# A change to a kernel

A Trainium2 kernel in Tile. Each change is traced through the code before it is run; then its result is given, and at the end why.

## The inputs

From the reference program:

~~~python
D_MODEL = 2048
BATCH = 1
SEQ = 256
DEPTH = 1
DEC_BATCH = 1
DEC_SEQ = 64
PAST_LEN = 128
CHUNK = 64
Q_BLOCK = 128
EPS = 1e-6
NEG = -1e30
N_BRANCH = 4
BRANCH_W = D_MODEL // 4
HEAD_D = 64
H_A = BRANCH_W // HEAD_D
H_B = BRANCH_W // HEAD_D
N_PREV_CHUNKS = 8
B_REACH = N_PREV_CHUNKS * CHUNK
REL_CLIP = 256
H_C = BRANCH_W // (2 * HEAD_D)
T5_BUCKETS = 32
T5_MAX_DIST = 512
H_D = BRANCH_W // HEAD_D
MLA_NOPE = 64
MLA_ROPE = 32
MLA_V = 64
Q_LORA = 3 * D_MODEL // 16
KV_LORA = D_MODEL // 16
ROPE_THETA = 10000.0
MLA_SCALE = (MLA_NOPE + MLA_ROPE) ** -0.5
IN_WIDTHS = (3 * BRANCH_W, 3 * BRANCH_W, 3 * BRANCH_W, Q_LORA + KV_LORA + MLA_ROPE,
             N_BRANCH * BRANCH_W, N_BRANCH * D_MODEL)
D_IN = sum(IN_WIDTHS)
SPLIT_POINTS = tuple(int(c) for c in np.cumsum(IN_WIDTHS)[:-1])
kernel_name = 'hybrid_streaming_encoder_step'
_first_inputs = setup_inputs
_narrow_inputs = setup_inputs
~~~

The reference program's inputs, by name, type and shape:

~~~text
x_prompt: float32 [1, 256, 2048]
x_sample: float32 [1, 64, 2048]
cache_sb_k: float32 [1, 1, 128, 8, 64]
cache_sb_v: float32 [1, 1, 128, 8, 64]
cache_band_k: float32 [1, 1, 128, 8, 64]
cache_band_v: float32 [1, 1, 128, 8, 64]
cache_diff_k: float32 [1, 1, 128, 4, 2, 64]
cache_diff_v: float32 [1, 1, 128, 4, 128]
cache_mla_ckv: float32 [1, 1, 128, 128]
cache_mla_krope: float32 [1, 1, 128, 32]
norm_pre: float32 [1, 2048]
norm_post: float32 [1, 2048]
w_in: float32 [1, 2048, 15392]
band_bias: float32 [1, 513, 8]
t5_table: float32 [32, 4]
diff_lambda: float32 [1, 4, 64]
diff_subln: float32 [1, 128]
mla_q_norm: float32 [1, 384]
mla_w_q_up: float32 [1, 384, 768]
mla_kv_norm: float32 [1, 128]
mla_w_kv_up: float32 [1, 128, 1024]
w_branch: float32 [1, 4, 512, 2048]
w_out: float32 [1, 2048, 2048]
~~~

## The kernel

This version passes the check below. Parts that the changes do not touch are left out, as marked.

~~~python
import math
from contextlib import ExitStack
import numpy as np
import concourse.bass as bass
import concourse.tile as tile
from concourse import mybir
from concourse._compat import with_exitstack
F32 = mybir.dt.float32
F32R = mybir.dt.float32r
AF = mybir.ActivationFunctionType
OP = mybir.AluOpType
AX = mybir.AxisListType
D = 2048
KC = D // 128
SP = 256
SS = 64
T = SP + SS
PAST = 128
EPS = 1e-6
NEG = -1e30
DIN = 15392
COL_A, COL_B, COL_C, COL_D, COL_G, COL_M = 0, 1536, 3072, 4608, 5152, 7200
MLA_SCALE = 96.0 ** -0.5
LAM_INIT = 0.8 - 0.6 * math.exp(-0.0)
NCP = 192
C_TRI, C_MD, C_MS, C_CS, C_OH = 0, 128, 384, 512, 832
NCE = 1216
def make_consts():
# ... lines 29 to 44 left out
    cq = np.concatenate([np.tile(cos, (8, 1)), np.tile(sin, (8, 1))], axis=1).astype(np.float32)
# ... lines 46 to 53 left out
def hybrid_streaming_kernel(ctx, tc, ins, outs):
    nc = tc.nc
    ctx.enter_context(tc.manual_schedule())
    PSUM = bass.MemoryType.PSUM
    def flat(ap, spec):
        return ap.rearrange(spec)
# ... lines 60 to 69 left out
    def rows(ap):
        names = "l b s" + "".join(" d%d" % i for i in range(len(ap.shape) - 3))
        tail = " ".join("d%d" % i for i in range(len(ap.shape) - 3))
        return ap.rearrange(f"{names} -> (l b s) ({tail})")
    O = {k: v if len(v.shape) == 2 else rows(v) for k, v in outs.items() if k not in ("xp", "xs")}
    CKT = {"A": ins["sb_k_t"], "B": ins["band_k_t"], "C": ins["diff_k_t"]}
    CV = {"A": rows(ins["cache_sb_v"]), "B": rows(ins["cache_band_v"]), "C": rows(ins["cache_diff_v"])}
    OUTK = {"A": "o_sb_k_t", "B": "o_band_k_t", "C": "o_diff_k_t"}
    OUTV = {"A": ("sb_v_p", "sb_v_s"), "B": ("band_v_p", "band_v_s"), "C": ("diff_v_p", "diff_v_s")}
    cpool = ctx.enter_context(tc.tile_pool(name="cpool", bufs=1))
    wpool = ctx.enter_context(tc.tile_pool(name="wpool", bufs=1))
    xpool = ctx.enter_context(tc.tile_pool(name="xpool", bufs=1))
    sgpool = ctx.enter_context(tc.tile_pool(name="sgpool", bufs=1))
    dpool = ctx.enter_context(tc.tile_pool(name="dpool", bufs=1, space=bass.MemoryType.DRAM))
    psm = ctx.enter_context(tc.tile_pool(name="psm", bufs=2, space=PSUM))
    psa = ctx.enter_context(tc.tile_pool(name="psa", bufs=4, space=PSUM))
    turn = [0]
    def new_pm():
        turn[0] ^= 1
        return psm.tile([128, 2, 512], F32, name="pm", tag=f"pm{turn[0]}", bufs=1)
    def spare_pm():
        return psm.tile([128, 2, 512], F32, name="sp", tag=f"pm{turn[0] ^ 1}", bufs=1)
    def att():
        return psa.tile([128, 512], F32, name="att", tag="att", bufs=4)
    ppool_ctx = ExitStack()
    ppool = ppool_ctx.enter_context(tc.tile_pool(name="ppool", bufs=1))
    xf = ppool.tile([128, KC, T + 1], F32, name="xf")
    xsq = ppool.tile([128, KC, T], F32, name="xsq")
    cp = cpool.tile([128, NCP], F32, name="cp")
    ident, sel = cp[:, 0:128], cp[:, 128:192]
    wkr = ppool.tile([128, KC, 32], F32, name="wkr")
    nrm = cpool.tile([128, 24], F32, name="nrm")
    npost = nrm[:, 0:16]
    def load_x(a, b, q=nc.sync, r=slice(0, 128)):
        q.dma_start(xf[r, a:b, :], ins["x_t"][r, a:b, :])
    eps = cpool.tile([128, 1], F32, name="eps")
    nc.gpsimd.memset(eps, EPS)
    warm = cpool.tile([128, 1], F32, name="warm")
    ones = cpool.tile([128, 128], F32, name="ones")
    nc.gpsimd.memset(ones, 1.0)
    spin = spare_pm()[:, 0]
    for _ in range(8):
        nc.tensor.matmul(spin[:, 0:128], ones, ones, start=True, stop=True)
    xhi = xpool.tile([128, KC, T], F32R, name="xhi", tag="xhi")
    xlo = xpool.tile([128, KC, T], F32R, name="xlo", tag="xlo")
    gate = xpool.tile([128, 4, 4, T], F32, name="gate", tag="gate")
    rstat = cpool.tile([128, 8], F32, name="rstat")
    rbc = cpool.tile([128, 2, T], F32, name="rbc")
    def rb(n, i=0, rows=slice(0, 128), cols=slice(0, T)):
        w = cols.stop - cols.start
        r = rbc[rows, i:i + 1, cols]
        return r[:, 0] if n == 1 else r.to_broadcast([rows.stop - rows.start, n, w])
    def scaled(out, ps, n, i=0, rows=slice(0, 128), cols=slice(0, T)):
        nc.vector.tensor_tensor(out, ps, rb(n, i, rows, cols), op=OP.mult)
    NRAW, NHL = 4, 4
    units = []
    def std_unit(src, kn, cols, mm, post=None):
        units.append(dict(src=src, kn=kn, cols=cols, mm=mm, post=post))
    def emit_load(u):
        load_part(nc.sync, u, 0, u["kn"])
    def load_part(q, u, k0, k1, c0=0, c1=None, r=slice(0, 128)):
        kn, c = u["kn"], u["cols"]
        if "raw" not in u:
            u["raw"] = wpool.tile([128, 1024], F32, name="raw", tag="raw", bufs=NRAW)
        raw = u["raw"][:, :kn * c].rearrange("p (k c) -> p k c", k=kn)
        src = u["src"].rearrange("(k p) c -> p k c", p=128)
        q.dma_start(raw[r, k0:k1, c0:c1], src[r, k0:k1, c0:c1])
    def hi_part(u, a, b):
        if "hi" not in u:
            u["hi"] = wpool.tile([128, 1024], F32R, name="whi", tag="whi", bufs=NHL)
            u["lo"] = wpool.tile([128, 1024], F32R, name="wlo", tag="wlo", bufs=NHL)
        nc.scalar.activation(u["hi"][:, a:b], u["raw"][:, a:b], AF.Copy)
    def lo_part(u, a, b):
        nc.vector.tensor_tensor(u["lo"][:, a:b], u["raw"][:, a:b], u["hi"][:, a:b].bitcast(F32), op=OP.subtract)
    def emit_split(u):
        n = u["kn"] * u["cols"]
        hi = wpool.tile([128, 1024], F32R, name="whi", tag="whi", bufs=NHL)
        raw = u["raw"][:, :n]
        lo = wpool.tile([128, 1024], F32R, name="wlo", tag="wlo", bufs=NHL)
        h, l = hi[:, :n], lo[:, :n]
        if u.get("perm"):
            raw = raw.rearrange("p (h t c) -> p t h c", t=2, c=64)
            h = h.rearrange("p (t h c) -> p t h c", t=2, c=64)
            l = l.rearrange("p (t h c) -> p t h c", t=2, c=64)
        nc.scalar.activation(h, raw, AF.Copy)
        nc.vector.tensor_tensor(l, raw, h.bitcast(F32), op=OP.subtract)
        u["hi"], u["lo"] = hi, lo
    def mm3(out, wh, wl, xh, xl, first, last):
        nc.tensor.matmul(out, wh, xh, start=first, stop=False)
        nc.tensor.matmul(out, wh, xl, start=False, stop=False)
        nc.tensor.matmul(out, wl, xh, start=False, stop=last)
    def group(wsrc, r0, c0, KN, xh, xl, post, x0=0, pers=4, cols=256):
        box = {}
        assert pers * cols == 1024
        def mk(j):
            def mm(u):
                if j == 0:
                    box["ps"] = new_pm()
                ps = box["ps"]
                h = u["hi"].rearrange("p (k c) -> p k c", c=cols)
                l = u["lo"].rearrange("p (k c) -> p k c", c=cols)
                for kk in range(pers):
                    k = j * pers + kk
                    for m in range(cols // 128):
                        mm3(ps[:, m, :T], h[:, kk, m * 128:(m + 1) * 128], l[:, kk, m * 128:(m + 1) * 128],
                            xh()[:, x0 + k, :], xl()[:, x0 + k, :], k == 0, k == KN - 1)
            return mm
        for j in range(KN // pers):
            last = j == KN // pers - 1
            std_unit(wsrc[r0 + j * pers * 128:r0 + (j + 1) * pers * 128, c0:c0 + cols], pers, cols, mk(j),
                     (lambda: post(box["ps"])) if last else None)
            units[-1]["left"] = KN // pers - 1 - j if j else 0
    XH, XL = (lambda: xhi), (lambda: xlo)
    def win(c0, post):
        group(w_in, 0, c0, KC, XH, XL, post)
    later = []
    slot = [0]
    def step(gens, active=None):
        for g in list(gens if active is None else gens[:active]):
            if g[1] > slot[0]:
                continue
            try:
                w = next(g[0])
                g[1] = slot[0] + (w or 1)
            except StopIteration:
                gens.remove(g)
    def spare_ok(most):
        return slot[0] >= len(units) or 0 < units[slot[0]].get("left", 0) <= most
    def pair(*gens):
        live = [dict(gen=g, due=0, bar=None) for g in gens]
# ... lines 200 to 221 left out
        def append(self, g):
            super().append([g, 0])
    light, heavy = Queue(), Queue()
    def defer(fn, n=2):
        later.append([slot[0] + n, fn])
    def run_background():
        for e in list(later):
            if e[0] <= slot[0]:
                later.remove(e)
                e[1]()
        step(light)
        if slot[0] >= M["last_q"]:
            step(heavy, 1)
    R = {}
    p1_ctx = ExitStack()
    def open_phase1():
        p1 = p1_ctx.enter_context(tc.tile_pool(name="p1", bufs=1))
        R["p1"] = p1
        ce = p1.tile([128, C_OH], F32, name="ce")
        nc.scalar.dma_start(ce, ins["ce"][:, 0:C_OH])
        oh = p1.tile([128, 384], F32, name="oh", tag="bp", bufs=2)
        nc.scalar.dma_start(oh, ins["ce"][:, C_OH:NCE])
        R["oh"] = oh
        R["ce"] = ce
        cq = p1.tile([128, 2, T], F32, name="cq", tag="vt", bufs=1)
        nc.scalar.dma_start(cq, ins["cq"].rearrange("p (o t) -> p o t", o=2))
        R["cq"] = cq
        R["trr"] = p1.tile([128, 256], F32R, name="trr")
        mdz = p1.tile([128, 256], F32, name="mdz")
        nc.gpsimd.memset(mdz, 0.0)
        nc.gpsimd.memset(mdz[0:64, 192:256], NEG)
        R["mdz"] = mdz
        sm = p1.tile([128, 64], F32, name="smallp")
        R["sm"] = sm
        nc.gpsimd.tensor_copy(sm[:, 0:5], nrm[:, 16:21])
        dl = ins["diff_lambda"].rearrange("l i d -> (l i d)")
        lv = p1.tile([128, 256], F32, name="lv", tag="lv")
        nc.scalar.dma_start(lv, bass.AP(tensor=dl.tensor, offset=dl.offset, ap=[[0, 128], [1, 256]]))
        R["lv"] = lv
        tab = p1.tile([128, 4], F32, name="tab")
        nc.gpsimd.memset(tab, 0.0)
        nc.scalar.dma_start(tab[0:32, :], ins["t5_table"])
        R["tab"] = tab
        scr = dpool.tile([128, 12, 384], F32, name="scr")
        R["scr"] = scr
        bb = ins["bb"]
        nc.scalar.dma_start(scr[:, 0:8, :], bass.AP(tensor=bb.tensor, offset=bb.offset,
                                                    ap=[[0, 128], [384, 8], [1, 384]]))
    def setup_small():
        yield 6
        sm, p1 = R["sm"], R["p1"]
        lv = R["lv"].rearrange("p (a b d) -> p a b d", a=2, b=2)
        pr = p1.tile([128, 2, 64], F32, name="lvp", tag="lvp")
        nc.vector.tensor_tensor(pr, lv[:, :, 0, :], lv[:, :, 1, :], op=OP.mult)
        nc.vector.tensor_reduce(sm[:, 8:10], pr, axis=AX.X, op=OP.add)
        nc.scalar.activation(sm[:, 10:12], sm[:, 8:10], AF.Exp)
        nc.vector.tensor_tensor(sm[:, 12:13], sm[:, 11:12], sm[:, 10:11], op=OP.subtract)
        nc.vector.tensor_scalar(sm[:, 13:14], sm[:, 12:13], -LAM_INIT, None, op0=OP.add)
        nc.vector.memset(sm[:, 14:15], 1.0)
        nc.vector.tensor_copy(sm[64:128, 14:15], sm[64:128, 13:14])
        nc.vector.tensor_scalar(sm[:, 15:16], sm[:, 4:5], 1.0 - LAM_INIT, None, op0=OP.mult)
        nc.scalar.activation(R["trr"][:, 0:128], R["ce"][:, C_TRI:C_TRI + 128], AF.Copy)
        nc.scalar.activation(R["trr"][:, 128:256], ones, AF.Copy)
        yield
        ps = att()
        nc.tensor.matmul(ps[0:4, :384], R["tab"], R["oh"], start=True, stop=True)
        t5 = p1.tile([4, 384], F32, name="t5", tag="t0", bufs=2)
        nc.vector.tensor_copy(t5, ps[0:4, :384])
        t5d = dpool.tile([4, 384], F32, name="t5d")
        nc.gpsimd.dma_start(t5d, t5)
        t = t5d[0]
        nc.gpsimd.dma_start(R["scr"][:, 8:12, :], bass.AP(tensor=t.tensor, offset=t.offset,
                                                          ap=[[0, 128], [384, 4], [1, 384]]))
    def toeplitz(dst, h, c0, n, r=128):
        s = R["scr"][0, h]
        nc.gpsimd.dma_start(dst, bass.AP(tensor=s.tensor, offset=s.offset + 127 + c0,
                                         ap=[[12 * 384 - 1, r], [1, n]]))
    def load_bias(heads):
        p1 = R["p1"]
        bp = p1.tile([128, 2, 256], F32, name="bp", tag="bp", bufs=2)
        bs = p1.tile([128, 192], F32, name="bs", tag="bs", bufs=2)
# ... lines 303 to 311 left out
    def copy_on(i, out, in_):
        if i % 2 == 0:
            nc.vector.tensor_copy(out, in_)
        else:
            nc.scalar.activation(out, in_, AF.Copy)
    def qblk(q, p):
        return q[:, p, 256:384]
    def softmax_front(S, SSp, bias, bsamp, scale, z, mx, st):
        for j in range(2):
            b = bias[j]
            nc.vector.tensor_tensor_reduce(z[:, j * 384:j * 384 + 128], S[j][:, 0:128], b[:, 128:256], scale, -3e38,
                                           OP.add, OP.max, mx[:, 2 * j:2 * j + 1])
            nc.vector.tensor_tensor_reduce(z[:, j * 384 + 128:j * 384 + 384], S[j][:, 128:384], b, scale, -3e38,
                                           OP.add, OP.max, mx[:, 2 * j + 1:2 * j + 2])
        SSp, zs = SSp
        nc.vector.tensor_tensor_reduce(zs, SSp, bsamp, scale, -3e38, OP.add, OP.max, mx[:, 4:5])
        nc.vector.tensor_scalar(mx[:, 5:10], mx[:, 0:5], -1.0, None, op0=OP.mult)
        for c, (a, b) in enumerate(BLK):
            nc.scalar.activation(z[:, a:b], z[:, a:b], AF.Exp, bias=mx[:, 5 + c:6 + c], accum_out=st[:, c:c + 1])
    BLK = ((0, 128), (128, 384), (384, 512), (512, 768), (768, 960))
    def pv64(z, v, vc, n, p):
        o = att()
        for blk, (a, b), first in ((0, (0, 256), True), (1, (128, 256), False), (2, (256, 320), True),
                                   (3, (256, 320), False)):
            for j in range(2):
                nc.tensor.matmul(o[64 * j:64 * j + 64, a:b], v[:, blk, vc + 64 * j:vc + 64 * j + 64], z[j][blk],
                                 start=first, stop=not first)
        put(n, p, o[:, :T])
    done = {}
    def put(n, m, o):
        if done.get(("g", n, m)):
            nc.vector.tensor_tensor(gate[:, n, m, :], o, gate[:, n, m, :], op=OP.mult)
        else:
            nc.scalar.activation(gate[:, n, m, :], o, AF.Copy)
        done[("o", n, m)] = True
    def gate_post(n, m0):
        def post(ps):
            s = R["p1"].tile([128, 2, T], F32, name="sg1", tag="vt", bufs=1)
# ... lines 350 to 367 left out
    def transposes_pt(z, p):
        p1 = R["p1"]
        zt = p1.tile([128, 1024], F32, name="zt", tag="t1", bufs=2)
# ... lines 371 to 374 left out
        else:
            tps = [att(), att()]
            ts = att()[:, 0:256].rearrange("p (a c) -> p a c", a=2)
        for j, tp in enumerate(tps):
            for b in range(3):
                nc.tensor.transpose(tp[:, b * 128:(b + 1) * 128], z[:, j * 384 + b * 128:j * 384 + (b + 1) * 128], ident)
        nc.tensor.transpose(ts[:, 0], z[:, 832:960], ident)
        nc.tensor.transpose(ts[:, 1], z[:, 768:896], ident)
        for j, tp in enumerate(tps):
            copy_on(j, zt[:, j * 384:(j + 1) * 384], tp[:, :384])
        copy_on(1, zt[:, 768:1024].rearrange("p (a c) -> p a c", a=2), ts)
        return zt
    def attn_softmax(kind, n, hf, p, q, k, v, bias_heads=None):
        p1 = R["p1"]
        if kind == "D":
            yield 2
        if bias_heads is not None:
            bp, bsamp = load_bias(bias_heads)
            bias = [bp[:, 0], bp[:, 1 if len(bias_heads) > 1 else 0]]
        else:
            bias = [R["mdz"]] * 2
            bsamp = R["mdz"][:, 0:192]
        z = p1.tile([128, 1024], F32, name="z", tag="t0", bufs=2)
        mx = p1.tile([128, 16], F32, name="mx", tag="mx", bufs=4)
        st = p1.tile([128, 16], F32, name="st", tag="st", bufs=4)
        yield 0, 1
        if p == 0:
            sp = spare_pm()
            S = [sp[:, 0], sp[:, 1]]
        else:
            S = [att(), att()]
        if kind == "D":
            for j in range(2):
                qh = q[:, 2 * p + j, :]
                nc.tensor.matmul(S[j][:, 0:128], qh[:, 0:128], k[:, j, 0:128], start=True, stop=True)
                nc.tensor.matmul(S[j][:, 128:384], qh[:, 128:256], k[:, j, 0:256], start=True, stop=True)
            scale = MLA_SCALE
        else:
            for a, n_k in ((0, 128), (128, 256)):
                for j in range(2):
                    r = slice(64 * j, 64 * j + 64)
                    nc.tensor.matmul(S[j][:, a:a + n_k], q[r, p, a:a + 128], k[r, p, 0:n_k], start=True, stop=True)
            scale = 1.0
        yield 0, 0
# ... lines 419 to 455 left out
        zt = p1.tile([128, 1024], F32, name="zt", tag="t1", bufs=2)
# ... lines 457 to 471 left out
        oc = p1.tile([128, 2, T], F32, name="oc", tag="t2", bufs=2)
# ... lines 473 to 479 left out
    def rnorm(r, sq, n):
        ps = att()
        nc.tensor.matmul(ps[:, :T], ones, sq, start=True, stop=True)
        nc.scalar.activation(r, ps[:, :T], AF.Sqrt, bias=eps, scale=1.0 / n)
        nc.vector.reciprocal(r, r)
    def rnorm_front(sq, n):
        ps = att()
        rs = R["p1"].tile([128, 8], F32, name="rs", tag="rs", bufs=4)
        for t, a in enumerate((0, 128, 192)):
            nc.tensor.matmul(ps[:, 2 * t:2 * t + 2], sq[:, a:a + 128], ones[:, 0:2], start=True, stop=True)
        nc.scalar.activation(rs[:, 0:6], ps[:, 0:6], AF.Sqrt, bias=eps, scale=1.0 / n)
        nc.vector.reciprocal(rs[:, 0:6], rs[:, 0:6])
        return rs
    def rnorm_back(rs):
        ps = att()
        for t, a in enumerate((0, 128, 192)):
            nc.tensor.transpose(ps[:, a:a + 128], rs[:, 2 * t:2 * t + 1].to_broadcast([128, 128]), ident)
        return ps[:, :T]
    def attn_stick(n, hf, p, q, k, v):
        p1 = R["p1"]
        t0 = p1.tile([128, 1024], F32, name="a0", tag="t0", bufs=2)
        t1 = p1.tile([128, 1024], F32, name="a1", tag="t1", bufs=2)
        t2 = p1.tile([128, 1024], F32, name="a2", tag="t2", bufs=2)
        yield 0, 1
        if p == 0:
            sp = spare_pm()
            S = [sp[:, 0], sp[:, 1], sp[:, :, 384:512]]
        else:
            S = [att(), att(), None]
        for kb, a, b in ((0, 0, 256), (128, 256, 384)):
            for j in range(2):
                r = slice(64 * j, 64 * j + 64)
                nc.tensor.matmul(S[j][:, a:b], k[r, p, kb:kb + 128], q[r, p, kb:256], start=True, stop=True)
        yield 0, 0
        if p:
            S[2] = att()[:, 0:256].rearrange("p (a c) -> p a c", a=2)
        nc.tensor.matmul(S[2][:, 0], k[:, p, 256:384], qblk(q, p), start=True, stop=True)
        nc.tensor.matmul(S[2][:, 1], k[:, p, 320:448], qblk(q, p), start=True, stop=True)
        def into(t):
            pr = t[:, 0:768].rearrange("p (b j c) -> p j b c", b=3, j=2)
            return [(pr[:, j], S[j][:, 0:384].rearrange("p (b c) -> p b c", b=3)) for j in range(2)] + [
                (t[:, 768:1024].rearrange("p (a c) -> p a c", a=2), S[2])]
        for (o2, s), (o1, _) in zip(into(t2), into(t1)):
            nc.scalar.activation(o2, s, AF.Relu)
            nc.scalar.activation(o1, s, AF.Relu, scale=-1.0)
        yield 1
        nc.vector.tensor_tensor(t0, t1, t2, op=OP.add)
        nc.scalar.preload_act_table_set("natural_log_exp_and_others")
        nc.scalar.activation(t0, t0, AF.Exp, scale=-1.0)
        nc.scalar.activation(t0, t0, AF.Ln, bias=1.0)
        yield 3
        nc.vector.tensor_tensor(t2, t2, t0, op=OP.add)
        nc.vector.tensor_tensor(t1, t1, t0, op=OP.add)
        def mask(t):
            md = R["ce"][:, C_MD:C_MD + 384]
            for a, b in ((0, 256), (512, 896)):
                nc.vector.tensor_tensor(t[:, a:b], t[:, a:b], md[:, 0:b - a], op=OP.mult)
        mask(t2)
        yield 1
        while M.get("split"):
            yield 1
        M["split"] = True
        parts = ((0, 512), (512, 1024))
        hl = [[sgpool.tile([128, b - a], F32R, name=nm, tag="sg", bufs=4) for a, b in parts] for nm in ("lh", "ll")]
        for h, (a, b) in zip(hl[0], parts):
            nc.scalar.activation(h, t2[:, a:b], AF.Copy)
        yield 1
        for h, l, (a, b) in zip(*hl, parts):
            nc.vector.tensor_tensor(l, t2[:, a:b], h.bitcast(F32), op=OP.subtract)
        yield 2
        L = [att(), att()]
        tri, one = R["trr"][:, 0:128], R["trr"][:, 128:256]
        for g in range(2):
            for i, h in enumerate(hl):
                nc.tensor.matmul(L[g], tri, h[g], start=i == 0, stop=False)
        for i, h in enumerate(hl):
            nc.tensor.matmul(L[0][:, 256:512], one, h[1][:, 0:256], start=False, stop=i == 1)
            nc.tensor.matmul(L[1][:, 384:512], one, h[1][:, 256:384], start=False, stop=i == 1)
        M["split"] = False
        for s, (a, b) in zip(L, parts):
            nc.vector.tensor_tensor(t1[:, a:b], t1[:, a:b], s, op=OP.add)
        nc.scalar.activation(t1, t1, AF.Exp, scale=-1.0)
        yield 3
        mask(t1)
        yield 2, 0
        both = t1[:, 0:512].rearrange("p (b j c) -> p j b c", b=2, j=2)
        pv64([(both[:, j], t1[:, 512 + 128 * j:640 + 128 * j], t1[:, 896 + 64 * j:960 + 64 * j],
               t1[:, 768 + 64 * j:832 + 64 * j]) for j in range(2)], v, p * 128, n, 2 * hf + p)
    def half_branch(kind, n, hf, col):
        H = {}
        def post_q(ps):
            p1 = R["p1"]
            q = p1.tile([128, 2, 384], F32, name="q", tag="q", bufs=3)
            scaled(q[:, :, 0:256], ps[:, :, 0:256], 2, 1, cols=slice(0, 256))
            for j in range(2):
                mine, other = slice(64 * j, 64 * j + 64), slice(64 - 64 * j, 128 - 64 * j)
                to = slice(256 + 64 * j, 320 + 64 * j)
                nc.gpsimd.memset(q[other, :, to], 0.0)
                scaled(q[mine, :, to], ps[mine, :, 256:320], 2, 1, mine, slice(256, 320))
            H["q"] = q
        def post_k(ps):
            p1 = R["p1"]
            k = p1.tile([128, 2, 448], F32, name="k", tag="k", bufs=5)
            H["k"] = k
            scaled(k[:, :, 0:320], ps[:, :, :T], 2)
            f = slice(hf * 256, hf * 256 + 256)
            nc.gpsimd.dma_start(k[:, :, 320:448], CKT[kind][f, :].rearrange("(a p) t -> p a t", p=128))
            defer(lambda: nc.sync.dma_start(O[OUTK[kind]][f, :].rearrange("(a p) t -> p a t", p=128), k[:, :, 0:320]))
        def post_v(ps):
            p1 = R["p1"]
            vt = p1.tile([128, 2, T], F32, name="vt", tag="vt", bufs=1)
            nc.scalar.activation(vt, ps[:, :, :T], AF.Copy)
            v = p1.tile([128, 4, 256], F32, name="v", tag="v", bufs=3)
            H["v"] = v
            nc.gpsimd.memset(v[64:128, 3, :], 0.0)
            nc.gpsimd.dma_start(v[:, 2, :], CV[kind][:, hf * 256:hf * 256 + 256])
            light.append(v_prep(vt))
        def v_prep(vt):
            v = H["v"]
            yield 2
            tp = att()
            for b in range(2):
                for p in range(2):
                    nc.tensor.transpose(tp[:, b * 256 + p * 128:b * 256 + p * 128 + 128], vt[:, p, b * 128:(b + 1) * 128],
                                        ident)
            ts = att()
            for p in range(2):
                nc.tensor.transpose(ts[0:64, p * 128:(p + 1) * 128], vt[:, p, 256:320], ident)
            for b in range(2):
                nc.scalar.activation(v[:, b, :], tp[:, b * 256:(b + 1) * 256], AF.Copy, scale=rstat[:, 2 * b:2 * b + 1])
            nc.scalar.activation(v[0:64, 3, :], ts[0:64, 0:256], AF.Copy, scale=rstat[0:64, 4:5])
            c0 = hf * 256
            def store():
                nc.sync.dma_start(O[OUTV[kind][0]][:, c0:c0 + 256].rearrange("(t p) c -> p t c", p=128), v[:, 0:2, :])
                r0 = 64 if kind == "B" else 0
                nc.sync.dma_start(O[OUTV[kind][1]][r0:r0 + 64, c0:c0 + 256], v[0:64, 3, :])
            defer(store)
            if kind == "A":
                gens = [attn_stick(n, hf, p, H["q"], H["k"], v) for p in range(2)]
            else:
                heads = [[4 * hf + 2 * p, 4 * hf + 2 * p + 1] if kind == "B" else [8 + 2 * hf + p] for p in range(2)]
                gens = [attn_softmax(kind, n, hf, p, H["q"], H["k"], v, heads[p]) for p in range(2)]
            heavy.append(pair(*gens))
        return [lambda: win(col + hf * 256, post_q), lambda: win(col + 512 + hf * 256, post_k),
                lambda: win(col + 1024 + hf * 256, post_v)]
    M = {}
    def post_d1(ps):
        p1 = R["p1"]
        M["qd"] = p1.tile([128, 3, T], F32, name="qd", tag="t0", bufs=2)
        M["kvd"] = p1.tile([128, 3, T], F32, name="kvd", tag="t1", bufs=2)
        scaled(M["kvd"][:, 0, :], ps[1][:, :T], 1)
        scaled(M["qd"][:, 2, :], ps[0][:, :T], 1)
        nc.scalar.activation(M["kvd"][:, 1, :], M["kvd"][:, 0, :], AF.Square)
        M["pc"] = p1.tile([128, 128], F32, name="pc", tag="pc")
        nc.gpsimd.dma_start(M["pc"], ins["ckv_t"])
        M["kr"] = sgpool.tile([96, 448], F32, name="kr", tag="sg", bufs=4)
        nc.gpsimd.dma_start(M["kr"][64:96, T:448], ins["krope_t"])
        light.append(kv_norm())
    def kv_norm():
        p1 = R["p1"]
# ... lines 640 to 645 left out
        M["ch"] = sgpool.tile([128, 448], F32R, name="ch", tag="sg", bufs=4)
        M["cl"] = sgpool.tile([128, 448], F32R, name="cl", tag="sg", bufs=4)
# ... lines 648 to 652 left out
    def post_d0(ps):
        p1 = R["p1"]
        qd = M["qd"]
        scaled(qd[:, 0:2, :], ps[:, :, :T], 2)
        sq = p1.tile([128, 3, T], F32, name="sq", tag="t2", bufs=2)
        nc.scalar.activation(sq, qd, AF.Square)
        for k in (1, 2):
            nc.gpsimd.tensor_tensor(sq[:, 0, :], sq[:, 0, :], sq[:, k, :], op=OP.add)
        M["sq"] = sq
        light.append(q_norm())
    def q_norm():
        p1 = R["p1"]
# ... lines 665 to 669 left out
        M["qh"] = p1.tile([128, 3, T], F32R, name="qh", tag="t1", bufs=2)
        M["ql"] = p1.tile([128, 3, T], F32R, name="ql", tag="t2", bufs=2)
# ... lines 672 to 676 left out
    def krope_mm():
        M["krp"] = att()
        for k in range(KC):
            c = slice(32 * (k % 4), 32 * (k % 4) + 32)
            nc.tensor.matmul(M["krp"][c, :T], wkr[:, k, :], xf[:, k, :T], start=k < 4, stop=k >= KC - 4)
    def krope():
        p1, ce, kr = R["p1"], R["ce"], M["kr"]
        ka = p1.tile([128, 2, T], F32, name="ka", tag="t0", bufs=2)
# ... lines 685 to 692 left out
        kz = p1.tile([128, 2, 448], F32, name="kz", tag="t2", bufs=2)
# ... lines 694 to 700 left out
    def kv_unit(hf):
        def mm(u):
            p1 = R["p1"]
            h, l = u["hi"], u["lo"]
            ch, cl = M["ch"], M["cl"]
            ps = new_pm()
            for i in range(2):
                a = i * 128
                mm3(ps[:, i, :448], h[:, a:a + 128], l[:, a:a + 128], ch, cl, True, True)
            v = p1.tile([128, 4, 256], F32, name="v", tag="v", bufs=3)
            M["v", hf] = v
            nc.gpsimd.memset(v[64:128, 3, :], 0.0)
            pv = [att(), att()]
            TT = ((0, 128, 0), (128, 128, 1), (320, 128, 2), (256, 64, 3))
            for t, (a, n, blk) in enumerate(TT):
                mm3(pv[t // 2][:n, (t % 2) * 256:(t % 2) * 256 + 256], ch[:, a:a + n], cl[:, a:a + n], h[:, 256:512],
                    l[:, 256:512], True, True)
            nc.scalar.activation(v[:, 0:2, :], pv[0].rearrange("p (a c) -> p a c", a=2), AF.Copy)
            for i in range(2):
                k = p1.tile([128, 2, 448], F32, name="kd", tag="k", bufs=5)
                M["k", 2 * hf + i] = k
                nc.vector.tensor_copy(k[0:64, 0, :], ps[0:64, i, :448])
                nc.scalar.activation(k[0:64, 1, :], ps[64:128, i, :448], AF.Copy)
            nc.vector.tensor_copy(v[:, 2, :], pv[1][:, 0:256])
            nc.vector.tensor_copy(v[0:64, 3, :], pv[1][0:64, 256:512])
            for i in range(2):
                nc.vector.tensor_copy(M["k", 2 * hf + i][64:128], M["kz"][64:128])
        units.append(dict(src=w_kvup[:, hf * 512:(hf + 1) * 512], kn=1, cols=512, mm=mm, post=None, perm=True))
    def q_unit(u0):
        box = {}
        def mm(u):
            h = u["hi"][:, :768].rearrange("p (k c) -> p k c", c=256)
            l = u["lo"][:, :768].rearrange("p (k c) -> p k c", c=256)
            ps = new_pm()
            box["ps"] = ps
            for j in range(2):
                for k in range(3):
                    mm3(ps[:, j, :T], h[:, k, j * 128:(j + 1) * 128], l[:, k, j * 128:(j + 1) * 128],
                        M["qh"][:, k, :], M["ql"][:, k, :], k == 0, k == 2)
        def post_rope():
            p1, ps = R["p1"], box["ps"]
            cos, sin = R["cq"][:, 0, :], R["cq"][:, 1, :]
            x1, x2 = ps[:, 0, :T], ps[:, 1, :T]
            t = p1.tile([128, 3, T], F32, name="rq", tag="t0", bufs=2)
            nc.vector.tensor_tensor(t[:, 0, :], x1, cos, op=OP.mult)
            nc.vector.tensor_tensor(t[:, 2, :], x2, sin, op=OP.mult)
            nc.vector.tensor_tensor(t[:, 0, :], t[:, 0, :], t[:, 2, :], op=OP.subtract)
            nc.vector.tensor_tensor(t[:, 1, :], x2, cos, op=OP.mult)
            nc.vector.tensor_tensor(t[:, 2, :], x1, sin, op=OP.mult)
            nc.vector.tensor_tensor(t[:, 1, :], t[:, 1, :], t[:, 2, :], op=OP.add)
            for g in range(2):
                q = p1.tile([128, 4, T], F32, name="qm", tag="q", bufs=3)
                M["q", g] = q
                for i in range(2):
                    m = 32 * (2 * g + i)
                    for o in range(2):
                        nc.gpsimd.tensor_copy(q[64 + 32 * o:96 + 32 * o, 2 * i:2 * i + 2, :],
                                              t[m:m + 32, o:o + 1, :].to_broadcast([32, 2, T]))
        def post_nope():
            ps, g = box["ps"], u0 - 1
            q = M["q", g]
            for j in range(2):
                nc.scalar.activation(q[0:64, j:4:2, :], ps[64 * j:64 * j + 64, :, :T], AF.Copy)
            heavy.append(pair(*(attn_softmax("D", 3, g, p % 2, q, M["k", p], M["v", g])
                                for p in (2 * g, 2 * g + 1))))
        units.append(dict(src=w_qup[:, u0 * 256:(u0 + 1) * 256], kn=3, cols=256, mm=mm,
                          post=post_nope if u0 else post_rope))
    def d_units():
        box = []
        def mk(j):
            def mm(u):
# ... lines 772 to 775 left out
                for kk in range(2):
# ... lines 777 to 784 left out
                    for i, m in todo:
                        w, x = wx[i]
                        nc.tensor.matmul((box[0][:, m] if m < 2 else box[1][m - 2])[:, :T], w[:, kk, m * 128:(m + 1) * 128], x[:, k, :],
                                         start=k == 0 and i == 0, stop=k == KC - 1 and i == 2)
                if j == 7:
                    krope_mm()
            return mm
        def post():
            post_d1(box[1])
            post_d0(box[0])
            light.append(krope())
        for j in range(8):
            std_unit(w_in[j * 256:(j + 1) * 256, COL_D:COL_D + 512], 2, 512, mk(j), post if j == 7 else None)
    d_units()
    def gates(n, m):
        win(COL_G + n * 512 + m * 256, gate_post(n, 2 * m))
    aq, ak, av = half_branch("A", 0, 0, COL_A)
    aq()
    ak()
    kv_unit(0)
    kv_unit(1)
    q_unit(0)
    av()
    q_unit(1)
    gates(3, 0)
    q_unit(2)
    M["last_q"] = len(units)
    for n, m in ((3, 1), (0, 0), (0, 1)):
        gates(n, m)
    for f in (half_branch("A", 0, 1, COL_A) + half_branch("B", 1, 0, COL_B) + half_branch("B", 1, 1, COL_B) +
              half_branch("C", 2, 0, COL_C)):
        f()
    gates(1, 0)
    for f in half_branch("C", 2, 1, COL_C):
        f()
    gates(1, 1)
    for m in range(2):
        gates(2, m)
    n_phase1 = len(units)
    P2 = {}
    p2_ctx = ExitStack()
    SG = {}
    def merge_post(n):
        def post(ps):
            s = sgpool.tile([128, 2, T], F32, name="sg", tag="sg", bufs=4)
            scaled(s, ps[:, :, :T], 2)
            nc.scalar.activation(s, s, AF.Sigmoid)
            SG[n] = s
        return post
    def open_phase2():
        while light or heavy or later:
            slot[0] += 1
            run_background()
        p1_ctx.close()
        pool = p2_ctx.enter_context(tc.tile_pool(name="p2", bufs=1))
        P2["ghi"] = pool.tile([128, 16, T], F32R, name="ghi")
        P2["glo"] = pool.tile([128, 16, T], F32R, name="glo")
        P2["yhi"] = pool.tile([128, 16, T], F32R, name="yhi")
        P2["ylo"] = pool.tile([128, 16, T], F32R, name="ylo")
        P2["pool"] = pool
    def split_gated(n):
        def fn():
            g = gate[:, n]
            h, l = P2["ghi"][:, 4 * n:4 * n + 4, :], P2["glo"][:, 4 * n:4 * n + 4, :]
            for m in range(4):
                nc.scalar.activation(h[:, m], g[:, m], AF.Copy)
                nc.vector.tensor_tensor(l[:, m], g[:, m], h[:, m].bitcast(F32), op=OP.subtract)
        return fn
    def branch_post(i, n, dp):
        def post(ps):
            if "scr" not in P2:
                P2["scr"] = xpool.tile([128, 4936], F32, name="scr2", tag="gate")
                P2["n"] = 0
            scr = P2["scr"]
            def part(c):
                return scr[:, 2048 + c * 640:2688 + c * 640].rearrange("p (a t) -> p a t", a=2)
# ... lines 861 to 874 left out
    GH, GL = (lambda: P2["ghi"]), (lambda: P2["glo"])
# ... lines 876 to 878 left out
        def branch(i, n):
            group(w_br, n * 512, dp * 256, 4, GH, GL, branch_post(i, n, dp), x0=4 * n)
# ... lines 881 to 892 left out
    E = {}
    def open_phase3():
        ytp = xpool.tile([128, 2, D], F32, name="ytp", tag="xhi")
        xrp = xpool.tile([128, 2, D], F32, name="xrp", tag="xlo")
# ... lines 897 to 905 left out
        npb = P2["pool"].tile([128, 256], F32, name="npb")
# ... lines 907 to 911 left out
    def out_post(e, n):
        def post(ps):
            sq = P2["scr"][:, 2048 + (e // 2 % 2) * 640:2688 + (e // 2 % 2) * 640].rearrange("p (a t) -> p a t", a=2)
            yg = sgpool.tile([128, 2, T], F32, name="yg", tag="sg", bufs=4)
            nc.scalar.activation(sq, ps[:, 0:n, :T], AF.Square)
            for i in range(n):
                nc.scalar.activation(yg[:, i, :], ps[:, i, :T], AF.Copy, scale=npost[:, e + i:e + i + 1])
            if e == 0:
                nc.vector.tensor_tensor(E["acc"], sq[:, 0, :], sq[:, 1, :], op=OP.add)
            else:
                for i in range(n):
                    nc.vector.tensor_tensor(E["acc"], E["acc"], sq[:, i, :], op=OP.add)
            if e == 12:
                nc.scalar.activation(E["fin"][:, 6:7], eps, AF.Sqrt)
                light.append(stat_acc())
            def tr():
                for t in range(2):
                    tp = att()
                    for i in range(n):
                        nc.tensor.transpose(tp[:, i * 128:(i + 1) * 128], yg[:, i, t * 128:(t + 1) * 128], ident)
                    nc.scalar.activation(E["y"][:, t, e * 128:(e + n) * 128], tp[:, 0:n * 128], AF.Copy)
                tp = att()
                for i in range(n):
                    nc.tensor.transpose(tp[0:64, i * 128:(i + 1) * 128], yg[:, i, 256:320], ident)
                r, c = (0, e) if e < 8 else (64, e - 8)
                nc.scalar.activation(E["ys"][r:r + 64, c * 128:(c + n) * 128], tp[0:64, 0:n * 128], AF.Copy)
            def gen():
                yield
                tr()
            light.append(gen())
        return post
    def stat_acc():
        yield 2
        ps = att()
        for t in range(2):
            nc.tensor.matmul(ps[:, 2 * t:2 * t + 2], E["acc"][:, t * 128:(t + 1) * 128], ones[:, 0:2],
                             start=True, stop=True)
        for h in range(2):
            nc.tensor.matmul(ps[64 * h:64 * h + 64, 4:6], E["acc"][:, 256:320], ones[:, 0:2], start=True, stop=True)
        nc.vector.tensor_scalar(E["fin"][:, 0:6], ps[:, 0:6], 1.0 / D, EPS, op0=OP.mult, op1=OP.add)
    def last_group(c0):
        us = []
        def tile_mm(t, j, ps):
            h, l = (us[j][k].rearrange("p (k c) -> p k c", c=256) for k in ("hi", "lo"))
            for kk in range(4):
                k = 4 * j + kk
                yh, yl = (P2["y" + n][:, k, 128 * t:128 * t + 128] if t < 2 else P2["g" + n][:, k, 0:128]
                          for n in ("hi", "lo"))
                nc.tensor.matmul(ps, yh, h[:, kk, :], start=k == 0, stop=False)
                nc.tensor.matmul(ps, yh, l[:, kk, :], start=False, stop=False)
                nc.tensor.matmul(ps, yl, h[:, kk, :], start=False, stop=k == KC - 1)
        def finish(t, ps):
            r, s = rstat[:, t:t + 1], rstat[:, 4 + t:5 + t]
            nc.scalar.activation(P2["scr"][:, 2048:2304], ps, AF.Square, accum_out=s)
            nc.scalar.activation(r, s, AF.Sqrt, bias=E["fin"][:, 2 * t:2 * t + 1], scale=1.0 / D)
            y, x = (E["y"][:, t], E["x"][:, t]) if t < 2 else (E["ys"], E["xs"])
            w = 0 if t < 2 else 64
            nc.vector.tensor_tensor(y[w:128, y.shape[1] - 256:], ps[w:128], E["npb"][w:128], op=OP.mult)
            nc.vector.reciprocal(r, r)
            for a in range(0, y.shape[1], 512):
                z = y[:, a:a + 512]
                nc.vector.scalar_tensor_tensor(z, z, r, x[:, a:a + 512], op0=OP.mult, op1=OP.add)
                if t < 2:
                    nc.sync.dma_start(o_xp[t * 128:(t + 1) * 128, a:a + 512], z)
                else:
                    for h, q in ((0, nc.sync), (1, nc.scalar)):
                        q.dma_start(o_xs[:, h * 1024 + a:h * 1024 + a + 512], z[64 * h:64 * h + 64])
        def new_ps():
            return new_pm()[:, 0, 0:256]
        def mk(j):
            def mm(u):
                us.append(u)
                if j == 0:
                    E["ps"] = new_ps()
                tile_mm(0, j, E["ps"])
            return mm
        def post():
            finish(0, E["ps"])
            for t in (1, 2):
                ps = new_ps()
                for j in range(4):
                    tile_mm(t, j, ps)
                finish(t, ps)
        for j in range(4):
            std_unit(w_out[j * 512:(j + 1) * 512, c0:c0 + 256], 4, 256, mk(j), post if j == 3 else None)
    YH, YL = (lambda: P2["yhi"]), (lambda: P2["ylo"])
    pre[len(units)] = [open_phase3]
    for g in range(7):
        group(w_out, 0, g * 256, KC, YH, YL, out_post(2 * g, 2))
    last_group(D - 256)
    FIRST = 8
    for q, r in ((nc.sync, slice(0, 64)), (nc.scalar, slice(64, 128))):
        load_x(0, 1, q, r)
        load_part(q, units[0], 0, 1, 0, 256, r)
    load_part(nc.sync, units[0], 0, 1, 256, 512)
    nc.scalar.activation(warm, eps, AF.Copy)
    def first_load(i):
        for k in (1,) if i == 0 else (0, 1) if i < 3 else ():
            load_x(2 * i + k, 2 * i + k + 1)
            load_part(nc.sync, units[i], k, k + 1)
        if i >= 3:
            load_x(2 * i, 2 * i + 2)
            emit_load(units[i])
    for i in range(NRAW):
        first_load(i)
    TN = ((0, 128), (1, 128), (2, 64))
    def x_hi(k):
        nc.scalar.activation(xhi[:, k, :], xf[:, k, :T], AF.Copy, scale=xf[:, k, T:T + 1])
    def x_lo(k):
        nc.vector.scalar_tensor_tensor(xlo[:, k, :], xf[:, k, :T], xf[:, k, T:T + 1], xhi[:, k, :].bitcast(F32),
                                       op0=OP.mult, op1=OP.subtract)
    def x_square(c):
        nc.scalar.activation(xsq[:, 4 * c:4 * c + 4, :], xf[:, 4 * c:4 * c + 4, :T], AF.Square)
    def x_sum(a, n, c):
        nc.vector.tensor_tensor(xsq[:, a:a + n, :], xsq[:, a:a + n, :], xsq[:, c:c + n, :], op=OP.add)
    def kr_scale():
        nc.vector.tensor_tensor(wkr, wkr, xf[:, :, T:T + 1].to_broadcast([128, KC, 32]), op=OP.mult)
    def x_rms():
        acc = xsq[:, 0, :]
        ps = M["rms"] = att()
        for t, n in TN:
            nc.tensor.matmul(ps[:n, 2 * t:2 * t + 2], acc[:, t * 128:t * 128 + n], ones[:, 0:2], start=True, stop=True)
        nc.scalar.activation(rstat[:, 0:4], ps[:, 0:4], AF.Sqrt, bias=eps, scale=1.0 / D)
        nc.scalar.activation(rstat[0:64, 4:6], ps[0:64, 4:6], AF.Sqrt, bias=eps[0:64], scale=1.0 / D)
        nc.vector.reciprocal(rstat[:, 0:4], rstat[:, 0:4])
        nc.vector.reciprocal(rstat[0:64, 4:6], rstat[0:64, 4:6])
    def x_rbc():
        tp = M["rms"][:, 64:64 + T]
        for t, n in TN:
            nc.tensor.transpose(tp[:, t * 128:t * 128 + n], rstat[:n, 2 * t:2 * t + 1].to_broadcast([n, 128]), ident[:n, :n])
        nc.scalar.activation(rbc[:, 0, :], tp, AF.Copy)
        nc.vector.tensor_scalar(rbc[:, 1, :], tp, 0.125, None, op0=OP.mult)
        ppool_ctx.close()
        open_phase1()
        light.append(setup_small())
        nc.gpsimd.dma_start(O["o_band_k_past"], rows(ins["cache_band_k"])[64:128, :])
        nc.gpsimd.dma_start(O["band_v_s"][0:64, :], CV["B"][64:128, :])
    early = {1: [lambda: x_square(0)],
             3: [lambda: x_square(1), lambda: x_sum(0, 4, 4)],
             4: [lambda: x_square(2), lambda: x_sum(0, 4, 8)],
             5: [lambda: x_square(3), lambda: x_sum(0, 4, 12)],
             6: [lambda: x_sum(0, 2, 2), lambda: x_sum(0, 1, 1), kr_scale]}
    late = {8: x_rbc}
    late_post = {7: 8}
    AHEAD = NHL - 1
    def first_split(i):
        u = units[i]
        for k in range(2):
            cuts = ((0, 256), (256, 512)) if i + k == 0 else ((0, 512),)
            x_hi(2 * i + k)
            for a, b in cuts:
                hi_part(u, 512 * k + a, 512 * k + b)
            x_lo(2 * i + k)
            for a, b in cuts:
                lo_part(u, 512 * k + a, 512 * k + b)
    for i in range(AHEAD):
        first_split(i)
        first_load(NRAW + i)
    for i, u in enumerate(units):
        slot[0] = i
        if FIRST <= i + NRAW - 1 < len(units):
            emit_load(units[i + NRAW - 1])
        for fn in pre.get(i, ()):
            fn()
        for fn in early.get(i, ()):
            fn()
        if i + AHEAD < FIRST:
# ... lines 1079 to 1090 left out
        for j, at in late_post.items():
# ... lines 1092 to 1096 left out
_INS = ["x_prompt", "x_sample", "cache_sb_v", "cache_band_k", "cache_band_v", "cache_diff_v",
        "w_in", "t5_table",
        "diff_lambda", "norm_post", "mla_w_kv_up", "w_branch", "w_out"]
_OUTS = [("xp", (1, SP, D)), ("xs", (1, SS, D)),
# ... lines 1101 to 1104 left out
def kernel(**inputs):
# ... lines 1106 to 1111 left out
    x_t = np.concatenate([np.concatenate([x_p, x_s]), np.asarray(inputs["norm_pre"])]).T
# ... lines 1113 to 1125 left out
    feed, ins, outs = {}, {}, {}
    for n, a in arrays.items():
        feed[f"in_{n}"] = a
        ins[n] = nc.dram_tensor(f"in_{n}", a.shape, mybir.dt.from_np(a.dtype), kind="ExternalInput").ap()
    for n, s in _OUTS:
        outs[n] = nc.dram_tensor(f"out_{n}", s, F32, kind="ExternalOutput").ap()
# ... lines 1132 to 1135 left out
    def token_major(a, shape):
        a = np.ascontiguousarray(a.T)
        return a[:SP].reshape(1, 1, SP, *shape), a[SP:].reshape(1, 1, SS, *shape)
# ... lines 1139 to 1147 left out
~~~

## The check

Each version is built for the chip and then run in the instruction-level simulator with its race detector on. The run must end, and the outputs must be finite and agree with the reference within bounds. A version can fail by a data race, a semaphore race, a deadlock, NaN or inf, wrong values, a read of memory that it has not written, or a refusal by the build. The simulator fills memory that was never written with NaN and refuses most reads of bytes that still belong to an earlier tile. Tile gives a tile its slot at its first write; tiles of one tag take their slots in the order in which the code first writes them, while other ready work may be reordered; a deadlock over slots is found when the kernel is built.

## Change 1, to the kernel above

~~~diff
--- before.py
+++ after.py
@@ -100,8 +100,8 @@
     wkr = ppool.tile([128, KC, 32], F32, name="wkr")
     nrm = cpool.tile([128, 24], F32, name="nrm")
     npost = nrm[:, 0:16]
-    def load_x(a, b, q=nc.sync, r=slice(0, 128)):
-        q.dma_start(xf[r, a:b, :], ins["x_t"][r, a:b, :])
+    def load_x(a, b):
+        nc.sync.dma_start(xf[:, a:b, :], ins["x_t"][:, a:b, :])
     eps = cpool.tile([128, 1], F32, name="eps")
     nc.gpsimd.memset(eps, EPS)
     warm = cpool.tile([128, 1], F32, name="warm")
@@ -127,13 +127,13 @@
         units.append(dict(src=src, kn=kn, cols=cols, mm=mm, post=post))
     def emit_load(u):
         load_part(nc.sync, u, 0, u["kn"])
-    def load_part(q, u, k0, k1, c0=0, c1=None, r=slice(0, 128)):
+    def load_part(q, u, k0, k1, c0=0, c1=None):
         kn, c = u["kn"], u["cols"]
         if "raw" not in u:
             u["raw"] = wpool.tile([128, 1024], F32, name="raw", tag="raw", bufs=NRAW)
         raw = u["raw"][:, :kn * c].rearrange("p (k c) -> p k c", k=kn)
         src = u["src"].rearrange("(k p) c -> p k c", p=128)
-        q.dma_start(raw[r, k0:k1, c0:c1], src[r, k0:k1, c0:c1])
+        q.dma_start(raw[:, k0:k1, c0:c1], src[:, k0:k1, c0:c1])
     def hi_part(u, a, b):
         if "hi" not in u:
             u["hi"] = wpool.tile([128, 1024], F32R, name="whi", tag="whi", bufs=NHL)
@@ -546,7 +546,7 @@
         yield 1
         for h, l, (a, b) in zip(*hl, parts):
             nc.vector.tensor_tensor(l, t2[:, a:b], h.bitcast(F32), op=OP.subtract)
-        yield 2
+        yield 3
         L = [att(), att()]
         tri, one = R["trr"][:, 0:128], R["trr"][:, 128:256]
         for g in range(2):
@@ -802,14 +802,15 @@
     aq()
     ak()
     kv_unit(0)
+    av()
     kv_unit(1)
+    gates(3, 0)
     q_unit(0)
-    av()
+    gates(3, 1)
     q_unit(1)
-    gates(3, 0)
     q_unit(2)
     M["last_q"] = len(units)
-    for n, m in ((3, 1), (0, 0), (0, 1)):
+    for n, m in ((0, 0), (0, 1)):
         gates(n, m)
     for f in (half_branch("A", 0, 1, COL_A) + half_branch("B", 1, 0, COL_B) + half_branch("B", 1, 1, COL_B) +
               half_branch("C", 2, 0, COL_C)):
@@ -1000,10 +1001,9 @@
         group(w_out, 0, g * 256, KC, YH, YL, out_post(2 * g, 2))
     last_group(D - 256)
     FIRST = 8
-    for q, r in ((nc.sync, slice(0, 64)), (nc.scalar, slice(64, 128))):
-        load_x(0, 1, q, r)
-        load_part(q, units[0], 0, 1, 0, 256, r)
-    load_part(nc.sync, units[0], 0, 1, 256, 512)
+    load_part(nc.scalar, units[0], 0, 1, 0, 256)
+    load_x(0, 1)
+    load_part(nc.scalar, units[0], 0, 1, 256, 512)
     nc.scalar.activation(warm, eps, AF.Copy)
     def first_load(i):
         for k in (1,) if i == 0 else (0, 1) if i < 3 else ():
@@ -1022,10 +1022,13 @@
                                        op0=OP.mult, op1=OP.subtract)
     def x_square(c):
         nc.scalar.activation(xsq[:, 4 * c:4 * c + 4, :], xf[:, 4 * c:4 * c + 4, :T], AF.Square)
-    def x_sum(a, n, c):
-        nc.vector.tensor_tensor(xsq[:, a:a + n, :], xsq[:, a:a + n, :], xsq[:, c:c + n, :], op=OP.add)
+    def x_square_pool(c):
+        x = xf[:, 4 * c:4 * c + 4, :T]
+        nc.gpsimd.tensor_tensor(xsq[:, 4 * c:4 * c + 4, :], x, x, op=OP.mult)
+    def x_sum(a, n, c, on=nc.vector):
+        on.tensor_tensor(xsq[:, a:a + n, :], xsq[:, a:a + n, :], xsq[:, c:c + n, :], op=OP.add)
     def kr_scale():
-        nc.vector.tensor_tensor(wkr, wkr, xf[:, :, T:T + 1].to_broadcast([128, KC, 32]), op=OP.mult)
+        nc.gpsimd.tensor_tensor(wkr, wkr, xf[:, :, T:T + 1].to_broadcast([128, KC, 32]), op=OP.mult)
     def x_rms():
         acc = xsq[:, 0, :]
         ps = M["rms"] = att()
@@ -1046,11 +1049,12 @@
         light.append(setup_small())
         nc.gpsimd.dma_start(O["o_band_k_past"], rows(ins["cache_band_k"])[64:128, :])
         nc.gpsimd.dma_start(O["band_v_s"][0:64, :], CV["B"][64:128, :])
-    early = {1: [lambda: x_square(0)],
-             3: [lambda: x_square(1), lambda: x_sum(0, 4, 4)],
-             4: [lambda: x_square(2), lambda: x_sum(0, 4, 8)],
-             5: [lambda: x_square(3), lambda: x_sum(0, 4, 12)],
-             6: [lambda: x_sum(0, 2, 2), lambda: x_sum(0, 1, 1), kr_scale]}
+    early = {0: [lambda: x_square_pool(0)],
+             1: [lambda: x_square(1)] + [lambda n=n: x_sum(0, n, n, nc.gpsimd) for n in (4, 2, 1)],
+             3: [lambda: x_square(2)],
+             5: [lambda: x_square(3), lambda: x_sum(8, 4, 12)],
+             6: [lambda: x_sum(8, 2, 10), lambda: x_sum(8, 1, 9), lambda: x_sum(0, 1, 8)]}
+    early[4] = [kr_scale]
     late = {8: x_rbc}
     late_post = {7: 8}
     AHEAD = NHL - 1
~~~

### Trace

1. The hunks, in order.
- `load_x` loses its queue and row arguments; it writes `xf[:, a:b, :]` from SP.
- `load_part` loses its row slice; same `raw` tag (4 slots).
- `attn_stick`: `yield 2` becomes `yield 3` before `L = [att(), att()]`.
- Unit order: was `kv_unit(0), kv_unit(1), q_unit(0), av, q_unit(1), gates(3,0), q_unit(2)`. It becomes `kv_unit(0), av, kv_unit(1), gates(3,0), q_unit(0), gates(3,1), q_unit(1), q_unit(2)`. This touches tags `raw`, `whi`, `wlo`, `pm0/pm1`, `v`, `k`, `q`, `vt`.
- The first loads: unit 0's chunk 0 comes in two column halves from ACT, and `xf` chunk 0 in one DMA from SP.
- `x_square_pool` is new; `x_sum` takes an engine; `kr_scale` moves to Pool.
- The `early` table is rebuilt; it touches `xsq`, `xf` and `wkr`.

2. Start loads: are all bytes of unit 0 and `xf` chunk 0 still written? `load_part(nc.scalar, units[0], 0, 1, 0, 256)` and the call with 256, 512 cover columns 0 to 511 of k=0. `first_load(0)` covers k=1 for both tensors. `load_x(0, 1)` covers chunk 0 on all 128 partitions. No remaining printed call passes `q` or `r` to `load_x`, and `emit_load` passes four arguments. Coverage is complete, and Tile places the waits between these DMAs and `x_hi`/`hi_part`.

3. Squares and sums: is the total of 16 chunks still formed? `early[0]` squares chunks 0-3 on Pool. `early[1]` squares 4-7 on ACT, then folds with n = 4, 2, 1: 0-3 += 4-7, 0-1 += 2-3, 0 += 1. `lambda n=n` binds each value. `early[3]` squares 8-11, `early[5]` squares 12-15 and does 8-11 += 12-15. `early[6]` does 8-9 += 10-11, 8 += 9, 0 += 8. Chunk 0 ends with all sixteen, before `x_rms` reads `xsq[:, 0, :]` for `x_rbc` at 8 (the loop lines that call `x_rms` are left out). All operands are SBUF float32, so the Trainium skill's ban on Pool in PSUM is not met.

4. Pool neighbours: the three folds are consecutive Pool instructions over the same partitions. The Trainium skill's GPSIMD page warns that the cores are not ordered with each other, but each core keeps partitions 16k to 16k+15 here, and Tile tracks the dependencies. `kr_scale` at 4 reads column T of every `xf` chunk; the loads of the last chunk are issued by lines that are left out, so only the fact that its consumer `krope_mm` runs at j == 7 is visible. Nothing printed goes wrong.

5. `yield 3` in `attn_stick` only delays the PSUM matmuls; the `M["split"]` flag is held one slot longer, and the four `sg` tiles with it. The generator stays in `heavy`, which starts at `M["last_q"]`.

6. Slots of `k`, `v`, `q` under the new order. `k`: A's `k` plus four `kd` = 5 of 5. `v`: `M["v",0]`, A's `v`, `M["v",1]` = 3 of 3. `q`: A's `q`, two `qm` = 3 of 3. No fourth or sixth tile is needed before the attention runs, so these tags do not wait.

7. Tag `vt`, `bufs=1`. Three users are printed: `cq = p1.tile([128, 2, T], F32, name="cq", tag="vt", bufs=1)`, filled by a DMA in `open_phase1`; `vt` in `post_v`; `sg1` in `gate_post`. `cq` is read in `post_rope`: `cos, sin = R["cq"][:, 0, :], R["cq"][:, 1, :]`. Before the change `q_unit(0)`, whose post is `post_rope`, stood in front of `av()`, so every printed read of `cq` preceded the first write of `vt`.

8. New unit numbers: `d_units` 0-7, `aq` 8-11, `ak` 12-15, `kv_unit(0)` 16, `av` 17-20, `kv_unit(1)` 21, `gates(3,0)` 22-25, `q_unit(0)` 26. At unit 20 `post_v` issues `nc.scalar.activation(vt, ps[:, :, :T], AF.Copy)`, the first write of `vt`. The single slot belongs to `cq`, whose release depends on all its accessors, `post_rope` at unit 26 included. So this ACT instruction waits for the VectorE multiplies of unit 26.

9. Could the stale slot simply be taken over, giving a bad read instead? The slot is freed only by a release that depends on every access of `cq`, and the read at unit 26 is an access of that same tile. The write waits; it does not overwrite.

10. Could unit 26 be done first? Follow its needs. `post_rope` needs the matmuls of unit 26, which need that unit's `whi`/`wlo` tiles. These tags have `NHL = 4` slots, first written in code order. Units 22, 23, 24, 25 are the four preceding users, so unit 26's `whi` needs the slot of unit 22, released only after unit 22's matmuls.

11. Can unit 22's matmuls run? At j == 0 `gates(3,0)` calls `new_pm()`. `turn` toggles per call: `av` takes one tag, say pm0, at unit 17; `kv_unit(1)` takes pm1 at 21; `gates(3,0)` takes pm0 at 22. Each pm tag has `bufs=1`. `av`'s pm0 tile is read by the blocked `activation(vt, ...)` and so is not released. Unit 22's first matmul waits for it.

12. The cycle therefore closes: `vt` write → `cq` release → `post_rope` of unit 26 → `whi` of unit 26 → matmuls of unit 22 → pm0 release → `vt` write. Reordering cannot open it, because each link is a slot or a data dependency. In program order it is shorter still: the split of unit 26 is an ACT `activation` in `emit_split`, and with the split running three units ahead it is queued at about unit 23, behind the blocked `vt` copy of unit 20; `tc.manual_schedule()` keeps ACT's instructions in the order written.

13. The `sg1` tile of unit 25 also sits on tag `vt` ahead of unit 26 and would wait in the same way; most of `gate_post` is left out, and the finding does not need it. `krope`, also left out in part, may read `cq` too, but it is queued at unit 7 or 8 and changes nothing here.

14. Weighing: the loads, the sums and the Pool moves hold on the printed lines. The reorder of `av()` ahead of `q_unit(0)` makes the one slot of `vt` wait for a reader that itself waits for that slot, on every schedule. A deadlock over slots should be found when the kernel is built, before any value is computed, so the forecast is a deadlock.

Verdict before the run: it deadlocks (chance of passing: 4 in 100).

### Result

The version deadlocked.

~~~text
DeadlockException: Deadlock detected!
Tile vt_998 (needed by I-999, InstActivation from kernel.py::591) is waiting for a slot of tag 'vt' (without tag= or offset=, a tile's tag is its name) of pool 'p1' (bufs=1); all of that tag's slots are held by cq_490.
Tile raw_1145 (needed by I-1146, InstDMACopy from kernel.py::136) is waiting for a slot of tag 'raw' (without tag= or offset=, a tile's tag is its name) of pool 'wpool' (bufs=4); all of that tag's slots are held by raw_1003, raw_1043, raw_1074, raw_1115.
Tile pm_1049 (needed by I-1050, InstMatmult from kernel.py::158) is waiting for a slot of tag 'pm1' of pool 'psm' (bufs=1); all of that tag's slots are held by pm_883.
If the tiles on a line above must be live at the same time, raise bufs= for their tag or give some of them another tag.
  line 1136, in kernel: with tile.TileContext(nc) as tc:
~~~

## Trying a fix

Steps 8 and 12 found it: vt_998 waits for cq_490, and pm_1049 waits on pm1, held by pm_883, which the blocked copy must read. The repair gives cq a slot outside vt; the existing sg slots are its size, so the new unit order stays.

~~~diff
--- before.py
+++ after.py
@@ -244,5 +244,5 @@
         R["oh"] = oh
         R["ce"] = ce
-        cq = p1.tile([128, 2, T], F32, name="cq", tag="vt", bufs=1)
+        cq = sgpool.tile([128, 2, T], F32, name="cq", tag="sg", bufs=4)
         nc.scalar.dma_start(cq, ins["cq"].rearrange("p (o t) -> p o t", o=2))
         R["cq"] = cq
~~~

The vt copy no longer waits for unit 26. Before M["last_q"], the printed users of sg are kr, ch, cl and cq, four tiles for four slots; their last uses precede the lh and ll tiles. The slot already measures 2560 bytes, so SBUF does not grow, whereas another vt slot could overflow it. A left-out sg user or later pressure on q, k and v under the shifted schedule remains a small risk. Chance of passing: 85 in 100.

The patched version deadlocked.

~~~text
DeadlockException: Deadlock detected!
Tile q_2280 (needed by I-2282, InstMemset from kernel.py::577) is waiting for a slot of tag 'q' (without tag= or offset=, a tile's tag is its name) of pool 'p1' (bufs=3); all of that tag's slots are held by q_1846, qm_1211, qm_1216.
Tile raw_2452 (needed by I-2453, InstDMACopy from kernel.py::136) is waiting for a slot of tag 'raw' (without tag= or offset=, a tile's tag is its name) of pool 'wpool' (bufs=4); all of that tag's slots are held by raw_2286, raw_2319, raw_2349, raw_2419.
Tile sp_2355 (needed by I-2356, InstMatmult from kernel.py::409) is waiting for a slot of tag 'pm1' of pool 'psm' (bufs=1); all of that tag's slots are held by pm_2148.
If the tiles on a line above must be live at the same time, raise bufs= for their tag or give some of them another tag.
  line 1136, in kernel: with tile.TileContext(nc) as tc:
~~~

### A second try, on top of the first

The run shows the cq deadlock gone; one it hid now shows. The memset of post_q needs q_2280; q_1846, qm_1211 and qm_1216 hold q. By count this is unit 56, branch B's first q; A's second q and both qm live. A qm is freed by D's score matmuls. One needs sp_2355 on pm1, held by pm_2148, likely the product this post_q must scale. The heavy queue runs too late: gates(3, 1) ahead of M["last_q"] moved its start from 29 to 33, and the attn_stick yield of 3 delays D again. Spare windows come once per four-unit group, so one late slot can cost a group. A repair must emit D's scores before unit 56; restoring these two delays does so without a larger q. Both are undone; the other moves stay.

~~~diff
--- before.py
+++ after.py
@@ -547,5 +547,5 @@
         for h, l, (a, b) in zip(*hl, parts):
             nc.vector.tensor_tensor(l, t2[:, a:b], h.bitcast(F32), op=OP.subtract)
-        yield 3
+        yield 2
         L = [att(), att()]
         tri, one = R["trr"][:, 0:128], R["trr"][:, 128:256]
@@ -807,9 +807,8 @@
     gates(3, 0)
     q_unit(0)
-    gates(3, 1)
     q_unit(1)
     q_unit(2)
     M["last_q"] = len(units)
-    for n, m in ((0, 0), (0, 1)):
+    for n, m in ((3, 1), (0, 0), (0, 1)):
         gates(n, m)
     for f in (half_branch("A", 0, 1, COL_A) + half_branch("B", 1, 0, COL_B) + half_branch("B", 1, 1, COL_B) +
~~~

M["last_q"] is 29 again, gates(3, 1) takes units 29 to 32, and the heavy queue starts at the same unit and with the same yields as in the passing kernel, so D's scores should precede unit 56. A fourth q slot would cost 5120 bytes in nearly full SBUF. cq is last read at unit 26, before attention needs sg. The remaining risk is the early units, where av and gates(3, 0) still precede q_unit(0), and the Pool sums, which no run has reached yet. Chance of passing: 88 in 100.

The patched version passed the check.

The run confirms that both deadlocks are gone for the check; it did not run on a chip. The two patches together cure them, but the second gives up the place of `gates(3, 1)` before `q_unit(1)` and the longer `attn_stick` yield; neither reversal was tested alone. "A repair must emit D's scores before unit 56" is too strong: `post_q` comes after that unit's matmuls, and the message offers more slots. The windows and the SBUF total rest on left-out lines.

## Why change 1 failed

Tile frees a slot only after all accessors of its tile. In the passing kernel `q_unit(0)` preceded `av()`, so the printed reads of `cq` came before the first `vt`.

The same rule decides the second fault. A new `q` needs the release of an earlier one, and so the score matmuls that read it. For `p == 0` those write a `spare_pm()` tile, whose tag also has one slot. If that slot belongs to the product which the waiting `post_q` must scale, the scores wait for `post_q` and `post_q` for the scores. The second patch starts the heavy queue four units earlier and holds `yield 2` in `attn_stick`; that this brought D's scores in before the new `q` is likely, since the body of `pair` is left out.

On a chip. The build stops while the instructions are being ordered, so no program exists and nothing reaches a chip.

The trace in hindsight. Steps 7 to 12 decided the first fault and hold. Step 11's tag name was only "say pm0"; the message shows `pm1`, the same ring. Step 10 closed the ring through `whi`; the message lists `raw` as the weight tag that is waiting, which fits the shorter ring at the end of step 12. The result settles step 9's doubt: the build stops and no stale read follows. Step 5 called `yield 3` a mere delay and step 6 counted the slots of `q` only until attention runs. Its conclusion that "these tags do not wait" is false for `q`, as the second message shows. The second fault lay beyond that count, at the next `q` after A's second half, and the trace named none. The start loads, the sums and the Pool moves passed in the patched version together with the rest; no run tested them alone.

To carry over. When units are reordered, check each tag of n slots for a first write at which n earlier tiles of that tag still await their last access, so that all of the tag's slots are held, and whether those accesses need something that the blocked write holds back: a PSUM slot, a weight slot, or, where `tc.manual_schedule()` fixes the order, work behind it in an engine's queue. Where the order or a yield also delays a queue of readers, carry the slot count past the point at which that queue starts.
